# A change to a kernel

A Trainium2 kernel in raw Bass. Each change is traced through the code before it is run; then its result is given, and at the end why.

## The inputs

From the reference program:

~~~python
D_MODEL = 1024
BATCH = 1
SEQ = 256
DEPTH = 2
BLOCK_Q = 128
EPS = 1e-6
NEG = -1e30
D_FF = 2816
MLA_HEADS = 8
MLA_Q_RANK = 256
MLA_KV_RANK = 128
MLA_NOPE = 64
MLA_ROPE = 32
MLA_V = 64
ROPE_THETA = 10000.0
SWA_HEADS = 8
SWA_KV_HEADS = 2
SWA_HD = 64
SWA_WINDOW = 128
NSA_HEADS = 8
NSA_KV_HEADS = 2
NSA_HD = 64
NSA_CMP_LEN = 32
NSA_CMP_STRIDE = 16
NSA_CMP_HIDDEN = 128
NSA_SEL_LEN = 64
NSA_TOPK = 16
NSA_WINDOW = 512
NSA_FORCE = 1e4
DIFF_HEADS = 4
DIFF_HD = 64
N_BUCKETS = 32
MAX_DIST = 128
N_BIAS_HEADS = SWA_HEADS + NSA_HEADS + DIFF_HEADS
N_BRANCH = 4
BRANCH_W = 512
IN_COLS = sum(COL_SIZES)
N_MIXERS = 2
N_ATTN_LAYERS = (DEPTH + 1) // 2
N_RET_LAYERS = DEPTH // 2
NORM_EPS = 1e-6
N_NORMS = 6
DILATED_GROUPS = ((128, 1), (512, 4), (2048, 16))
N_GROUPS = len(DILATED_GROUPS)
H_A = 16
DH_A = 64
D_A = H_A * DH_A
ATTN_IN_COLS = N_GROUPS * 3 * D_A
BLK = 64
NEG_INF = -1e30
NUM_BUCKETS = 32
REL_MAX_DISTANCE = 1024
H_R = 4
DK_R = D_MODEL // H_R
D_V = H_R * DV_R
def setup_inputs(seed=0):
    out = dict(first_inputs(seed))
    for name, value in second_inputs(seed + 1).items():
        if name != "x":
            out[name + "_2"] = value
    return out
def setup_inputs(seed=0):
    import zlib
    import numpy as np
    out = dict(_drawn_inputs(seed))
    spreads = {}
    factors = {'mla_q_norm': 5.474, 'swa_sinks': 3.882}
    for name, (base, spread) in spreads.items():
        noise = np.random.default_rng([zlib.crc32(name.encode()), seed]).standard_normal(out[name].shape)
        drawn = base * np.exp(spread * noise) if base else spread * noise
        out[name] = jnp.asarray(drawn.astype(out[name].dtype))
    for name, factor in factors.items():
        out[name] = (out[name] * factor).astype(out[name].dtype)
    return out
~~~

## The kernel

This version passes the check below. Parts that the changes do not touch are left out, as marked.

~~~python
from contextlib import ExitStack
import math
import numpy as np
import concourse.bass as bass
from concourse import mybir
F32 = mybir.dt.float32
BF16 = mybir.dt.bfloat16
F32R = mybir.dt.float32r
ALU = mybir.AluOpType
ACT = mybir.ActivationFunctionType
AX_X = mybir.AxisListType.X
P = 128
# ... lines 13 to 126 left out
def build(nc, stream, x_rows, norm_gT_2, gains_2, table_2, pick_2, ret_const, decay, norm_gT, mla_gT, sinks, posT, lam, subln, table_1, consts, flip_dram, pick_1, out):
    ctx = ExitStack()
    with ctx:
        def sb(name, shape, dt=F32):
            return ctx.enter_context(nc.sbuf_tensor(name, shape, dt))
        def sem(name):
            return ctx.enter_context(nc.semaphore(name))
# ... lines 134 to 212 left out
        probs_sb = work_all[:, 0:768].rearrange("p (n c) -> p n c", n=2)
# ... lines 214 to 258 left out
        table_masked = sem("table_masked")
        vec_ready = sem("vec_ready")
        vec_copied = sem("vec_copied")
        vec_stored = sem("vec_stored")
        hankel_in = sem("hankel_in")
        bias_psum = sem("bias_psum")
        bias_ready = sem("bias_ready")
        filled = sem("filled")
        dve_chain = sem("dve_chain")
        h_in = sem("h_in")
        part_ready = sem("part_ready")
        h_ready = sem("h_ready")
        final_added = sem("final_added")
        h_squared = sem("h_squared")
        h_mean = sem("h_mean")
        r_ready = sem("r_ready")
        diag_ready = sem("diag_ready")
        row_psum = sem("row_psum")
        row_ready = sem("row_ready")
        perm_psum = sem("perm_psum")
        perm_ready = sem("perm_ready")
        y_squared = sem("y_squared")
        y_mean = sem("y_mean")
        ry_ready = sem("ry_ready")
        gu_scaled = sem("gu_scaled")
        down_hi = sem("down_hi")
        hi_back = sem("hi_back")
        lo_back = sem("lo_back")
        xT_ready = sem("xT_ready")
        uT_dve_ready = sem("uT_dve_ready")
        uT_act_ready = sem("uT_act_ready")
        gu_ready = sem("gu_ready")
        silu_ready = sem("silu_ready")
        prod_ready = sem("prod_ready")
        hid_hi_ready = sem("hid_hi_ready")
        hi_ready = sem("hi_ready")
        lo_ready = sem("lo_ready")
        hidden_ready = sem("hidden_ready")
        piece_ready = sem("piece_ready")
        piece_act_out = sem("piece_act_out")
        piece_dve_out = sem("piece_dve_out")
        mla_squares = sem("mla_squares")
        mla_mean = sem("mla_mean")
        mla_inv = sem("mla_inv")
        mla_normed = sem("mla_normed")
        mla_cT_psum = sem("mla_cT_psum")
        mla_cT = sem("mla_cT")
        mla_roped = sem("mla_roped")
        gains_in = sem("gains_in")
        params_2_in = sem("params_2_in")
        table_2_masked = sem("table_2_masked")
        vec_2_ready = sem("vec_2_ready")
        vec_2_copied = sem("vec_2_copied")
        vec_2_stored = sem("vec_2_stored")
        flip_2_in = sem("flip_2_in")
        hankel_2_in = [sem(f"hankel_2_in_{n}") for n in range(4)]
        head_scored = sem("head_scored")
        max_2_ready = sem("max_2_ready")
        scores_2 = sem("scores_2")
        exp_2_done = sem("exp_2_done")
        turned_2 = sem("turned_2")
        pT_2_ready = sem("pT_2_ready")
        out_2 = sem("out_2")
        stored_2 = sem("stored_2")
        ret_const_in = sem("ret_const_in")
        decay_exp = sem("decay_exp")
        decay_one_minus = sem("decay_one_minus")
        decay_ln = sem("decay_ln")
        decay_ready = sem("decay_ready")
        ret_rotated = sem("ret_rotated")
        ret_scores = sem("ret_scores")
        ret_exp = sem("ret_exp")
        ret_inner = sem("ret_inner")
        ret_y = sem("ret_y")
        ret_moments = sem("ret_moments")
        ret_inv = sem("ret_inv")
        ret_swish = sem("ret_swish")
        ret_head = sem("ret_head")
        gates_ready = sem("gates_ready")
        y_diff_ready = sem("y_diff_ready")
# ... lines 339 to 344 stand in the diff
        cmp_gelu = sem("cmp_gelu")
        cmp_kv = sem("cmp_kv")
        cmp_kv_out = sem("cmp_kv_out")
        cmp_spread = sem("cmp_spread")
        cmp_vB = sem("cmp_vB")
        cmp_scores = sem("cmp_scores")
        cmp_shifted = sem("cmp_shifted")
        cmp_exp = sem("cmp_exp")
        cmp_probs = sem("cmp_probs")
        cmp_pT_psum = sem("cmp_pT_psum")
        cmp_pT = sem("cmp_pT")
        lam_sums = sem("lam_sums")
        lam_exps = sem("lam_exps")
        scores_ready = sem("scores_ready")
        biased = sem("biased")
        negmax_ready = sem("negmax_ready")
        exp_done = sem("exp_done")
        probs_turned = sem("probs_turned")
        pT_ready = sem("pT_ready")
        attn_out = sem("attn_out")
        diff_sq = sem("diff_sq")
        diff_inv = sem("diff_inv")
        gb_ready = sem("gb_ready")
        gate_scaled = sem("gate_scaled")
        sig_ready = sem("sig_ready")
        merged = sem("merged")
        x_stored = sem("x_stored")
        block = ctx.enter_context(nc.Block())
        H_DMAS = 4
        PARAM_DMAS = 6
        def layer_slot(l):
            return l * C_LAYER
        def mix_slot(l):
            return l * C_LAYER + C_FFN
        C2 = DEPTH * C_LAYER
        MIX_2 = [C_DIL, C_RET]
        HEADS_2 = 16
        NU2 = HEADS_2 * TT
        def layer_slot_2(i):
            return C2 + i * (2 * C_FFN + C_DIL)
        PIECES_DIL = 2 * (N_T + TT * C_A + 8 + MLA_H)
        PIECES_RET = PIECES_DIL + 8 * 8 + 4
        RET_PIECES = ([("qk", t) for t in range(16)] + [("row", 0, n) for n in range(8)]
                      + [("row", 1, n) for n in range(8)]
                      + [("row", 2, n) for n in range(8)] + [("turn", 0, n) for n in range(2)]
                      + [("row", 3, n) for n in range(8)] + [("turn", 1, n) for n in range(2)]
                      + [("turn", 2, n) for n in range(2)] + [("turn", 3, n) for n in range(2)])
        def dilated_copy(g):
            n, bank = (g - PIECES_DIL) % 8, ps[:, 6 + g % 2, :]
            b = ((g - PIECES_DIL) // 8) % 2
            if n < 6:
                return qkD[:, b, n, :], bank[:, 0:SEQ], (HD ** -0.5 if n % 2 == 0 else 1.0)
            return vD[:, b, n - 6, :], bank[:, 0:A_COLS], n - 6
        def dilated_turn_copy(g):
            kp, bank = g - (PIECES_DIL + 64), ps[:, 6 + g % 2, :]
            return (mT_2[:, 2 * kp:2 * kp + 2, :].rearrange("p k (j r) -> p k r j", r=4),
                    bank.rearrange("p (k r j) -> p k r j", k=2, r=4), None)
        def retention_copy(g):
            what, bank = RET_PIECES[g - PIECES_RET], ps[:, 6 + g % 2, :]
            if what[0] == "qk":
                return qkT[:, what[1], :], bank[:, 0:SEQ], 1.0
            hh, n = what[1:]
            if what[0] == "turn":
                k = 4 * hh + 2 * n
                return yT_2[:, k:k + 2, :].rearrange("p k t -> p (k t)"), bank, None
            a, tt = n // 2, n % 2
            return (None, (hh, a, tt), bank)
        def retention_row_parts(hh, a, tt, bank):
            out, o = [], a * A_COLS
            while o < (a + 1) * A_COLS:
                end = min((a + 1) * A_COLS, 1024 if o < 1024 else 1536)
                src = bank[:, o - a * A_COLS:end - a * A_COLS]
                out.append((swish[hh % 2][:, tt, o:end] if o < 1024 else vH[hh % 2][:, tt, o - 1024:end - 1024], src))
                o = end
            return out
        def units():
            out = []
            for n in range(8):
                out.append(dict(kind="mla", k=QK_M, scale=QK_M ** -0.5, bias=20, head=n))
            for n in (0, 4, 1, 5, 2, 6, 3, 7):
                out.append(dict(kind="swa", k=HD, scale=HD ** -0.5, bias=n, head=n))
            for n in range(8):
                out.append(dict(kind="diff", k=HD, scale=HD ** -0.5, bias=16 + n // 2, head=n // 2, map=n % 2))
            for kind in ("sel", "win"):
                for n in (0, 4, 1, 5, 2, 6, 3, 7):
                    out.append(dict(kind=kind, k=HD, scale=HD ** -0.5, bias=8 + n, head=n))
            return out
        UNITS = units()
        NU = len(UNITS)
        PAIRS = NU // 2
        def jobs(t):
            return 1 if UNITS[2 * t]["kind"] == "diff" else 2
        JOBS_LAYER = sum(jobs(t) for t in range(PAIRS))
        def jobs_before(l, t):
            return l * JOBS_LAYER + sum(jobs(n) for n in range(t))
# ... lines 440 to 452 left out
        def pair_soft(l, t):
            return soft[:, (l * PAIRS + t) % 2, :, :, :]
# ... lines 455 to 602 left out
        def _(pe):
# ... lines 604 to 836 left out
            def turn(l, t):
# ... lines 838 to 849 left out
                for j in range(jobs(t - 1)):
                    n = jobs_before(l, t - 1) + j
                    pe.wait_ge(probs_normed, n + 1)
                    if l or t > 1:
                        pe.wait_ge(pT_ready, jobs_before(l, t - 1))
                    for b in range(3):
                        last = pe.transpose(ps[:, 2 + j, b * P:(b + 1) * P], probs_sb[:, j, b * P:(b + 1) * P], ident)
# ... lines 857 to 895 left out
            def attention(l):
                for t in range(STEPS):
                    if 1 <= t <= PAIRS:
                        turn(l, t)
                    if t < PAIRS:
# ... lines 901 to 910 left out
                    if 1 <= t <= PAIRS:
# ... lines 912 to 1176 left out
        def _(act):
            def take_high(c):
# ... lines 1179 to 1181 left out
                act.activation(split_part(c, high(c)), split_part(c, ring[:, c % NS, :]), ACT.Copy)\
                    .then_inc(hi_ready, 1)
            def take_high_back(c):
                act.wait_ge(ring_used, emptied_before(c))
                act.activation(high(c)[:, 2 * D:], ring[:, c % NS, 2 * D:], ACT.Copy).then_inc(hi_back, 1)
            def norm(p, gain, residues=False):
# ... lines 1188 to 1195 left out
                for k in range(KD):
                    act.wait_ge(xT_ready, 4 * p + k // 2 + 1)
                    dst, src = turned_places(uTh, k, turned_psum(p, k), residues)
                    act.activation(dst, src, ACT.Copy, scale=gain[:, k:k + 1]).then_inc(uT_act_ready, 1)
                square(1)
            def ffn(f, c0):
                def tile(g, i=None):
# ... lines 1203 to 1209 left out
                    act.activation(high(c)[:, 2 * D:3 * D], ring[:, c % NS, 2 * D:3 * D], ACT.Copy).then_inc(down_hi, 1)
# ... lines 1211 to 1213 left out
                    act.activation(hid_hi[:, g % 2, :], prod[:, g % 2, :], ACT.Copy).then_inc(hid_hi_ready, 1)
                    if c + 2 < N_SLOTS:
# ... lines 1216 to 1218 left out
                        act.activation(high(c)[:, 0:2 * D], ring[:, c % NS, 0:2 * D], ACT.Copy).then_inc(hi_ready, 1)
# ... lines 1220 to 1226 left out
            def square_outputs(q):
                for n in range(4):
                    act.wait_ge(part_ready, 4 * q + n + 1)
                    act.activation(ps[:, 4 + n, :], ps[:, n, :], ACT.Square, scale=D ** -0.5,
                                   accum_out=y_sq[:, n // 2, n % 2:n % 2 + 1]).then_inc(y_squared, 1)
            def copy_2(g, where):
# ... lines 1233 to 1236 left out
                if dst is None:
                    hh, a, tt = src
                    for dst, part in retention_row_parts(hh, a, tt, token):
                        last = act.activation(dst, part, ACT.Copy, scale=r_tok[:, tt:tt + 1])
                elif token is None:
                    last = act.activation(dst, src, ACT.Copy)
                else:
                    last = act.activation(dst, src, ACT.Copy, scale=r_tok[:, token:token + 1])
# ... lines 1245 to 1265 left out
            def retention(c0):
# ... lines 1267 to 1273 left out
                def decay(hh):
                    if hh:
                        act.wait_ge(ret_inner, hh)
                    for d in range(2):
                        last = act.activation(decays[:, d, :], rel[:, d, :], ACT.Exp,
                                              scale=lg[:, 4, 4 * d + hh:4 * d + hh + 1])
# ... lines 1280 to 1283 left out
                    s, v = piece_copied(PIECES_RET + RET_PIECES.index(("row", hh, 0)) + 6)
                    act.wait_ge(s, v)
                    act.activation(swish[hh % 2][:, :, :], swish[hh % 2][:, :, :], ACT.Silu).then_inc(ret_swish, 1)
                act.wait_ge(ret_const_in, 16)
                act.wait_ge(decay_ready, 1)
                copies(16)
                decay(0)
                copies(8)
                swishes(0)
                for hh in range(RH):
                    if hh:
                        act.wait_ge(ret_head, hh)
                    if hh + 1 < RH:
                        copies(8)
                        swishes(hh + 1)
                    if hh:
                        copies(2)
                    if hh + 1 < RH:
                        decay(hh + 1)
                copies(2)
            def copy_piece(l, what, n, place, scale=None):
                dst, src = place
                act.wait_ge(piece_ready, piece(l, what, n) + 1)
                if scale is None:
                    act.activation(dst, src, ACT.Copy).then_inc(piece_act_out, 1)
                else:
                    act.activation(dst, src, ACT.Copy, scale=scale).then_inc(piece_act_out, 1)
            def projections(l):
                c0 = mix_slot(l)
                def copy_rows(a):
                    for n in (2 * a, 2 * a + 1):
                        copy_piece(l, "row", n, row_place(n), r_tok[:, n % TT:n % TT + 1])
                copy_rows(0)
                act.wait_ge(*piece_copied(piece(l, "row", 1)))
                for tt in range(TT):
                    for j, (o, w) in enumerate(((0, 256), (256, 128))):
                        last = act.activation(xn[:, tt, o:o + w], row[:, tt, o:o + w], ACT.Square,
                                              accum_out=ssq[:, 2 * j + tt:2 * j + tt + 1])
                last.then_inc(mla_squares, 1)
                take_high(c0 + 2)
                copy_rows(1)
                take_high(c0 + 3)
                copy_rows(2)
                take_high(c0 + T_SLOTS[0])
                copy_rows(3)
                act.wait_ge(*piece_copied(piece(l, "row", 7)))
                act.activation(gates[:, :, :], row[:, :, ROW["gate"]:ROW["gate"] + 24], ACT.Tanh,
                               scale=0.5).then_inc(gates_ready, 1)
                if l == 0:
                    act.wait_ge(lam_sums, DEPTH)
                    for n in range(DEPTH):
                        last = act.activation(nlam[:, n, 0:2], nlam[:, n, 2:4], ACT.Exp)
                    last.then_inc(lam_exps, 1)
                take_high(c0 + T_SLOTS[1])
                take_high(c0 + T_SLOTS[2])
                take_high(c0 + T_SLOTS[3])
                for n in range(0, 8, 2):
                    copy_piece(l, "up", n, up_place(n))
                for n in range(0, 8, 2):
                    copy_piece(l, "head", n, head_place(n))
                take_high(c0 + T_SLOTS[4])
            def compress(l, t):
                if t == 1:
                    act.wait_ge(cmp_hidden, l + 1)
                    act.activation(hidC[:, 0, :], ps[:, 2, 0:2 * NC], ACT.Gelu_apprx_tanh)
                    act.activation(hidC[:, 1, :], ps[:, 3, 0:2 * NC], ACT.Gelu_apprx_tanh).then_inc(cmp_gelu, 1)
                elif t == 5:
                    act.wait_ge(cmp_shifted, l + 1)
                    act.activation(ce[:, :, :, :], cs[:, :, :, :], ACT.Exp).then_inc(cmp_exp, 1)
            def exps(l, t):
                if t or l:
                    act.wait_ge(probs_turned, jobs_before(l, t))
                s = pair_soft(l, t)
                for j, u in enumerate(UNITS[2 * t:2 * t + 2]):
                    a = l * NU + 2 * t + j
                    x, p = biased_sb[:, j, :], probs_sb[:, j, :]
                    act.wait_ge(negmax_ready, a + 1)
                    act.activation(p[:, 0:P], x[:, 0:P], ACT.Exp, bias=s[:, 1, j, 0:1], accum_out=s[:, 2, j, 0:1])
                    last = act.activation(p[:, P:3 * P], x[:, P:3 * P], ACT.Exp, bias=s[:, 1, j, 1:2],
                                          accum_out=s[:, 2, j, 1:2])
# ... lines 1364 to 1369 stand in the diff
                    if l or t:
                        act.wait_ge(attn_out, jobs_before(l, t))
                    act.activation(pT_sb[:, j, :], ps[:, 2 + j, 0:3 * P], ACT.Copy).then_inc(pT_ready, 1)
            def gate(l, m):
                g = gates_before(m)
                act.wait_ge(gate_scaled, 32 * l + g + 1)
                act.activation(gate_place(m), gate_in[:, g % 2, :], ACT.Tanh, scale=0.5).then_inc(sig_ready, 1)
            def copy_outputs(l, t):
                if branch_copy(t) is None:
                    return
                dst, src = branch_copy(t)
                act.wait_ge(attn_out, jobs_before(l, t + 1))
                act.activation(dst.rearrange("p f t -> p (f t)"), src, ACT.Copy).then_inc(branch_in, 1)
            def copy_diff(l):
                for fp in range(2):
                    act.wait_ge(diff_turned, 2 * l + fp + 1)
                    act.activation(yT[0][:, 2 * fp:2 * fp + 2, :].rearrange("p f t -> p (f t)"), ps[:, 2 + fp, :],
                                   ACT.Copy).then_inc(branch_in, 1)
            def attention(l):
                for t in range(STEPS):
                    if 1 <= t <= PAIRS:
                        copy_pT(l, t - 1)
                    if t and merge_at(2 * t - 1) is not None:
# ... lines 1393 to 1398 stand in the diff
                        take_high(mix_slot(l) + SPLIT_STEPS[t])
                    compress(l, t)
                    if merge_at(2 * t) is not None:
                        gate(l, merge_at(2 * t))
                    if t == 14:
                        copy_diff(l)
                gate(l, merge_at(2 * STEPS - 1))
            def decay_exponents():
                act.wait_ge(params_2_in, 16 * 3)
                act.activation(lg[:, 1, :], lg[:, 0, :], ACT.Exp).then_inc(decay_exp, 1)
                act.wait_ge(decay_one_minus, 1)
                act.activation(lg[:, 3, :], lg[:, 2, :], ACT.Ln).then_inc(decay_ln, 1)
            for c in range(2):
                take_high(c)
            for l in range(DEPTH):
                norm(3 * l + 0, norm_g[:, l, 0, :])
                ffn(2 * l, layer_slot(l))
                take_high_back(layer_slot(l) + C_FFN)
                norm(3 * l + 1, norm_g[:, l, 1, :])
                take_high_back(layer_slot(l) + C_FFN + 1)
                act.wait_ge(r_ready, 3 * l + 2)
                projections(l)
                attention(l)
                for j in range(2):
                    take_high(layer_slot(l + 1) - C_FFN + j)
                norm(3 * l + 2, norm_g[:, l, 2, :])
                ffn(2 * l + 1, layer_slot(l + 1) - C_FFN)
            for n in range(4):
                tt, cols = n // 2, slice(512 * (n % 2), 512 * (n % 2) + 512)
                act.wait_ge(final_added, n + 1)
                act.activation(xn[:, tt, cols], h[:, tt, cols], ACT.Square, scale=D ** -0.5,
                               accum_out=y_sq[:, tt, n % 2:n % 2 + 1]).then_inc(y_squared, 1)
            for i in range(DEPTH):
                norm(6 + 3 * i, norm_g2[:, i, 0, :])
                ffn(4 + 2 * i, layer_slot_2(i))
                take_high_back(layer_slot_2(i) + C_FFN)
                square_outputs(6 + 3 * i)
                norm(7 + 3 * i, norm_g2[:, i, 1, :], residues=i == 0)
                if i == 0:
                    dilated(layer_slot_2(i) + C_FFN)
                    decay_exponents()
                else:
                    act.wait_ge(r_ready, 7 + 3 * i + 1)
                    retention(layer_slot_2(i) + C_FFN)
                for j in range(2):
                    take_high(layer_slot_2(i) + C_FFN + MIX_2[i] + j)
                square_outputs(7 + 3 * i)
                norm(8 + 3 * i, norm_g2[:, i, 2, :])
                ffn(5 + 2 * i, layer_slot_2(i) + C_FFN + MIX_2[i])
                square_outputs(8 + 3 * i)
        @block.vector
        def _(dve):
            chain = [0]
            def link(ins):
                chain[0] += 1
                ins.then_inc(dve_chain, 1)
                dve.wait_ge(dve_chain, chain[0])
            def take_low(c):
                dve.wait_ge(hi_ready, SPLIT_INDEX[c] + 1)
                dve.tensor_tensor(split_part(c, ring_lo[:, c % NS, :]), split_part(c, ring[:, c % NS, :]),
                                  split_part(c, high(c).bitcast(F32)), ALU.subtract).then_inc(lo_ready, 1)
            def take_low_back(c):
                dve.wait_ge(hi_back, BACK_SLOTS.index(c) + 1)
                dve.tensor_tensor(ring_lo[:, c % NS, 2 * D:], ring[:, c % NS, 2 * D:],
                                  high(c)[:, 2 * D:].bitcast(F32), ALU.subtract).then_inc(lo_back, 1)
            def norm(p, gain, residues=False, backs=()):
                for k in range(KD):
                    dve.wait_ge(uT_act_ready, KD * p + (k // 2) * 2 + 2)
                    dst, src = turned_places(uTl, k, turned_psum(p, k), residues)
                    hi = uTh[:, k, :].bitcast(F32)
                    if residues:
                        hi = hi.rearrange("p (r j) -> p j r", r=4)
                    dve.scalar_tensor_tensor(dst, src, gain[:, k:k + 1], hi, ALU.mult,
                                             ALU.subtract).then_inc(uT_dve_ready, 1)
                for c in backs[:1]:
                    take_low_back(c)
                dve.wait_ge(h_squared, 2 * (p + 1))
                dve.tensor_scalar(h_sq[:, :], h_sq[:, :], 1.0 / D, EPS, ALU.mult, ALU.add).then_inc(h_mean, 1)
                dve.wait_ge(r_ready, p + 1)
                for tt in range(TT):
# ... lines 1479 to 1704 left out
            def projections(l):
# ... lines 1706 to 1757 left out
                dve.engine_nop().then_inc(mla_roped, 1)
# ... lines 1759 to 1774 left out
                                  ap=[parts, [1, CMP_LEN], [SEQ, 2], [CMP_STRIDE, NC]])
                dve.tensor_tensor(blk, windows, pos[:, l, :].rearrange("p (l a b) -> p l a b", a=1, b=1)
                                  .to_broadcast([P, CMP_LEN, 2, NC]), ALU.add).then_inc(blocks_ready, 1)
            def compress(l, t):
                r = 8 * NC
                cs16 = cs.rearrange("p t h c -> p (t h) c")
                ce16 = ce.rearrange("p t h c -> p (t h) c")
                if t == 2:
                    dve.wait_ge(cmp_kv, l + 1)
                    dve.tensor_copy(cmps[:, 0:2 * NC], ps[:, 2, 64:64 + 2 * NC])
                    dve.tensor_copy(vc[0:NC, :], ps[0:NC, 2, 128:256]).then_inc(cmp_kv_out, 1)
                elif t == 3:
                    dve.wait_ge(cmp_spread, l + 1)
                    spread = ps[0:r, 2, 256:384].rearrange("p (k g d) -> p k g d", k=2, g=1).to_broadcast([r, 2, 4, HD])
                    own = head_of_row.rearrange("p (k g d) -> p k g d", k=2, d=1).to_broadcast([r, 2, 4, HD])
                    dve.tensor_tensor(vB[0:r, :, :, :].rearrange("p g k d -> p k g d"), spread, own,
                                      ALU.mult).then_inc(cmp_vB, 1)
                elif t == 4:
                    dve.wait_ge(cmp_scores, l + 1)
                    for kv in range(2):
                        for tt in range(TT):
                            last = dve.scalar_tensor_tensor(
                                cs[:, tt, 4 * kv:4 * kv + 4, :],
                                ps[:, 2 + kv, tt * 4 * NC:(tt + 1) * 4 * NC].rearrange("p (h c) -> p h c", h=4),
                                HD ** -0.5, cmp_neg[:, tt:tt + 1, :].to_broadcast([P, 4, NC]), ALU.mult, ALU.add)
                    link(last)
                    link(dve.tensor_reduce(cden[:, 0, :], cs16, AX_X, ALU.max))
                    dve.tensor_tensor(cs16, cs16, cden[:, 0, :].unsqueeze(2).to_broadcast([P, 16, NC]),
                                      ALU.subtract).then_inc(cmp_shifted, 1)
                elif t == 6:
                    dve.wait_ge(cmp_exp, l + 1)
                    for tt in range(TT):
                        last = dve.tensor_tensor(ce[:, tt, :, :], ce[:, tt, :, :],
                                                 cmp_ok[:, tt:tt + 1, :].to_broadcast([P, 8, NC]), ALU.mult)
                    link(last)
                    link(dve.tensor_reduce(cden[:, 1, :], ce16, AX_X, ALU.add))
                    link(dve.scalar_tensor_tensor(cden[:, 0, :], cden[:, 1, :], 0.0, cden[:, 1, :], ALU.is_equal, ALU.add))
                    link(dve.reciprocal(cden[:, 2, :], cden[:, 0, :]))
                    link(dve.tensor_tensor(cden[:, 1, :].rearrange("p (t h) -> p t h", t=TT),
                                           cden[:, 2, :].rearrange("p (t h) -> p t h", t=TT),
                                           gates[:, :, 0:24:3], ALU.mult))
                    dve.tensor_tensor(ce16, ce16, cden[:, 1, :].unsqueeze(2).to_broadcast([P, 16, NC]),
                                      ALU.mult).then_inc(cmp_probs, 1)
                elif t == 7:
                    dve.wait_ge(cmp_pT_psum, l + 1)
                    dve.tensor_copy(pcT[0:r, :], ps[0:r, 2, 0:SEQ]).then_inc(cmp_pT, 1)
            def bias_max(l, t):
                soft_ = pair_soft(l, t)
                for j, u in enumerate(UNITS[2 * t:2 * t + 2]):
                    a, b = l * NU + 2 * t + j, u["bias"]
                    dve.wait_ge(scores_ready, a + 1)
                    if a >= 2:
                        dve.wait_ge(exp_done, a - 1)
                    x, s = biased_sb[:, j, :], soft_[:, :, j, :]
                    dve.tensor_tensor_reduce(x[:, 0:P], ps[:, j, 0:P], bias[:, b, P:SEQ], u["scale"], NEG, ALU.add, ALU.max,
                                             accum_out=s[:, 0, 0:1])
                    dve.tensor_tensor_reduce(x[:, P:3 * P], ps[:, j, P:3 * P], bias[:, b, :], u["scale"], NEG, ALU.add,
                                             ALU.max, accum_out=s[:, 0, 1:2]).then_inc(biased, 1)
                    dve.wait_ge(biased, a + 1)
                    floor = sink[:, l, u["head"]:u["head"] + 1] if u["kind"] == "swa" else NEG
                    dve.tensor_scalar(s[:, 1, :], s[:, 0, :], floor, -1.0, ALU.max, ALU.mult).then_inc(negmax_ready, 1)
            def normalise(l, t):
                u, s = UNITS[2 * t], pair_soft(l, t)
                den, c = s[:, 2, :, :], s[:, 0, :, :]
                dve.wait_ge(exp_done, l * NU + 2 * t + 2)
                if u["kind"] == "swa":
                    link(dve.tensor_tensor(den, den, s[:, 3, :, :], ALU.add))
                link(dve.reciprocal(c, den))
                if u["kind"] in ("sel", "win"):
                    o = 3 * u["head"] + (1 if u["kind"] == "sel" else 2)
                    link(dve.tensor_tensor(c, c, gates[:, :, o:o + 13:12].rearrange("p t h -> p h t"), ALU.mult))
                elif u["kind"] == "diff":
                    link(dve.tensor_scalar(c[:, 1, :], c[:, 1, :], nlam[:, l, 2:3], None, ALU.mult))
                    x, y = probs_sb[:, 0, :], probs_sb[:, 1, :]
                    parts = (slice(0, P), slice(P, 3 * P))
                    for tt in range(TT):
                        last = dve.tensor_scalar(y[:, parts[tt]], y[:, parts[tt]], c[:, 1, tt:tt + 1], None, ALU.mult)
                    link(last)
                    for tt in range(TT):
                        last = dve.scalar_tensor_tensor(x[:, parts[tt]], x[:, parts[tt]], c[:, 0, tt:tt + 1],
# ... lines 1855 to 1864 stand in the diff
                if part == 0:
                    dve.wait_ge(attn_out, jobs_before(l, 12))
                    link(dve.tensor_copy(yR[:, 3, :, :], ps[:, 4:4 + TT, :]))
                    dve.engine_nop().then_inc(diff_taken, 1)
                else:
                    link(dve.tensor_tensor(sq, y, y, ALU.mult))
                    link(dve.tensor_reduce(ssq[:, 0:8], sq, AX_X, ALU.add))
                    dve.tensor_scalar(ssq[:, 0:8], ssq[:, 0:8], 1.0 / P, EPS, ALU.mult, ALU.add).then_inc(diff_sq, 1)
                    dve.wait_ge(diff_inv, l + 1)
                    link(dve.tensor_tensor(y, y, rsq[:, 0:8].unsqueeze(2).to_broadcast([P, 8, P]), ALU.mult))
                    dve.scalar_tensor_tensor(y, y, 1.0 - lam_init(l), sub[:, l:l + 1, :].to_broadcast([P, 8, P]),
                                             ALU.mult, ALU.mult).then_inc(y_diff_ready, 1)
            def scale_gate(l, m):
                g = gates_before(m)
                dve.wait_ge(gb_ready, N_MERGE * l + m + 1)
                if 32 * l + g >= 2:
                    dve.wait_ge(sig_ready, 32 * l + g - 1)
                dve.tensor_tensor(gate_in[:, g % 2, :], ps[:, 7 - m % 2, 0:SEQ], r_row[:, :],
                                  ALU.mult).then_inc(gate_scaled, 1)
            def add_branch(l, m):
                b, ct, gate, _, _, _ = merge_parts(m)
                n = 32 * l + branches_before(m)
                if gate:
                    dve.wait_ge(sig_ready, 32 * l + gates_before(m) + 1)
                else:
                    dve.wait_ge(gb_ready, N_MERGE * l + m + 1)
                    dve.wait_ge(sig_ready, 32 * (l + 1))
                x = ps[:, 7 - m % 2, SEQ:2 * SEQ]
                if b == 0:
                    dve.scalar_tensor_tensor(mT[:, ct, :], gate_place(m), 1.0, x, ALU.add, ALU.mult).then_inc(merged, 1)
                else:
                    link(dve.scalar_tensor_tensor(gated[m % 2], gate_place(m), 1.0, x, ALU.add, ALU.mult))
                    dve.wait_ge(merged, n)
                    dve.tensor_tensor(mT[:, ct, :], mT[:, ct, :], gated[m % 2], ALU.add).then_inc(merged, 1)
            def attention(l):
                def empty(i):
                    if tile_at(i) is not None:
                        copy_tile(l, tile_at(i))
                    else:
                        scale_gate(l, merge_at(i))
                def add(i):
                    if merge_at(i) is not None and merge_parts(merge_at(i))[3]:
                        add_branch(l, merge_at(i))
                for t in range(STEPS):
                    if t:
                        empty(2 * t - 1)
                    if t == 13:
                        diff_norm(l, 0)
                    if t < PAIRS:
                        bias_max(l, t)
                    if t:
                        add(2 * t - 1)
                    if t < PAIRS:
                        normalise(l, t)
                    if t == 13:
                        diff_norm(l, 1)
                    if t in SPLIT_STEPS:
                        take_low(mix_slot(l) + SPLIT_STEPS[t])
                    empty(2 * t)
                    compress(l, t)
                    add(2 * t)
                empty(2 * STEPS - 1)
                for m in range(32, N_MERGE):
                    add_branch(l, m)
            def decay_rates():
                dve.wait_ge(decay_exp, 1)
                link(dve.tensor_scalar(lg[:, 2, :], lg[:, 1, :], -1.0, 1.0, ALU.mult, ALU.add))
                dve.tensor_scalar(lg[:, 4, :], lg[:, 2, :], -1.0, 1.0, ALU.mult, ALU.add).then_inc(decay_one_minus, 1)
                dve.wait_ge(decay_one_minus, 1)
                link(dve.tensor_scalar(lg[:, 0, :], lg[:, 4, :], 1e-30, None, ALU.max))
                link(dve.reciprocal(lg[:, 4, :], lg[:, 0, :]))
                link(dve.tensor_tensor(lg[:, 0, :], lg[:, 4, :], lg[:, 1, :], ALU.mult))
                dve.wait_ge(decay_ln, 1)
                dve.tensor_tensor(lg[:, 4, :], lg[:, 0, :], lg[:, 3, :], ALU.mult).then_inc(decay_ready, 1)
            dve.memset(zero_bf[:, :], 0.0).then_inc(filled, 1)
            dve.memset(half_neg[:, :], -0.5).then_inc(filled, 1)
            dve.memset(ones[:, :], 1.0).then_inc(filled, 1)
            dve.memset(table_sb[:, 20:21][0:32], 0.0)
            dve.memset(qkT[32:33, 4, 0:21], NEG).then_inc(table_masked, 1)
            dve.wait_ge(vec_ready, 1)
# ... lines 1945 to 2213 left out
~~~

## The check

Each version is built for the chip and then run in the instruction-level simulator with its race detector on. The run must end, and the outputs must be finite and agree with the reference within bounds. A version can fail by a data race, a semaphore race, a deadlock, NaN or inf, wrong values, a read of memory that it has not written, or a refusal by the build. The simulator fills memory that was never written with NaN and refuses most reads of bytes that still belong to an earlier tile.

## Change 1, to the kernel above

~~~diff
--- before.py
+++ after.py
@@ -339,6 +339,7 @@
         diff_taken = sem("diff_taken")
         diff_turned = sem("diff_turned")
         probs_normed = sem("probs_normed")
+        factors_ready = sem("factors_ready")
         branch_in = sem("branch_in")
         blocks_ready = sem("blocks_ready")
         cmp_hidden = sem("cmp_hidden")
@@ -1364,6 +1365,15 @@
                     if u["kind"] == "swa":
                         last = act.activation(s[:, 3, j, :], s[:, 1, j, :], ACT.Exp, bias=sink[:, l, u["head"]:u["head"] + 1])
                     last.then_inc(exp_done, 1)
+            def normalise(l, t):
+                if jobs(t) == 1:
+                    return
+                act.wait_ge(factors_ready, l * (PAIRS - 4) + (t if t < 8 else t - 4) + 1)
+                c = pair_soft(l, t)[:, 0, :, :]
+                for j in range(2):
+                    p = probs_sb[:, j, :]
+                    act.activation(p[:, 0:P], p[:, 0:P], ACT.Copy, scale=c[:, j, 0:1])
+                    act.activation(p[:, P:3 * P], p[:, P:3 * P], ACT.Copy, scale=c[:, j, 1:2]).then_inc(probs_normed, 1)
             def copy_pT(l, t):
                 for j in range(jobs(t)):
                     act.wait_ge(probs_turned, jobs_before(l, t) + j + 1)
@@ -1393,6 +1403,7 @@
                         gate(l, merge_at(2 * t - 1))
                     if t < PAIRS:
                         exps(l, t)
+                        normalise(l, t)
                     if t >= 2:
                         copy_outputs(l, t - 2)
                     if t in SPLIT_STEPS:
@@ -1855,10 +1866,7 @@
                                                         y[:, parts[tt]], ALU.mult, ALU.add)
                     last.then_inc(probs_normed, 1)
                     return
-                for j in range(2):
-                    p = probs_sb[:, j, :]
-                    dve.tensor_scalar(p[:, 0:P], p[:, 0:P], c[:, j, 0:1], None, ALU.mult)
-                    dve.tensor_scalar(p[:, P:3 * P], p[:, P:3 * P], c[:, j, 1:2], None, ALU.mult).then_inc(probs_normed, 1)
+                dve.engine_nop().then_inc(factors_ready, 1)
             def diff_norm(l, part):
                 y = yR[:, 3, :, :].rearrange("p t (h d) -> p (t h) d", h=4)
                 sq = out_tmp.rearrange("p t (h d) -> p (t h) d", h=4)
~~~

### Trace

1. The hunks, in order.
- Hunk 1 adds the semaphore `factors_ready`.
- Hunk 2 adds the ACT helper `normalise(l, t)`. It reads `soft[:, parity, 0]`, rescales `probs_sb[:, j, :]` in place and increments `probs_normed` twice. Diff pairs return early.
- Hunk 3 calls it after `exps(l, t)`.
- Hunk 4 removes four DVE `tensor_scalar` instructions and their two `probs_normed` increments, and puts `dve.engine_nop().then_inc(factors_ready, 1)` there.

2. Is the wait value right? `UNITS` has 40 entries, so `PAIRS` is 20: mla 0–3, swa 4–7, diff 8–11, sel 12–15, win 16–19. DVE reaches the nop for 16 pairs, because the diff arm ends in `return`. ACT waits 1 at l=0, t=0; 8 at t=7; 9 at t=12 (12-4+1); 16 at t=19. At l=1, t=0 it waits 17, and at t=19 it waits 32. `PAIRS - 4` is 16, so the counts agree. The semaphore has one incrementing engine.

3. Are the factors complete when the nop fires? For mla, `link(dve.reciprocal(c, den))` waits on its own completion. For sel and win the gate multiply into `c` is also linked. For swa the sink addition is linked ahead of the reciprocal. The nop follows those waits, and it is an engine instruction, so ACT reads finished factors.

4. Are the exponentials complete before ACT rereads `p`? An ACT queue order alone would not establish data visibility. Here DVE waits `exp_done >= l * NU + 2 * t + 2`, which is 2 at the first pair, 26 at t=12 and 80 at the last pair of layer 1. The final increment is attached to the last exponential of the second unit. ACT then waits on `factors_ready`, so the return path covers the writes to both slots. For swa the last instruction is the sink exponential, issued after both probability writes on a strict FIFO engine.

5. Can DVE overwrite `c` while ACT reads it? The parity slot returns at pair t+2, where `bias_max` writes `s[:, 0]`. With a = l*NU+2t+4 for j=0, it waits `exp_done >= a - 1`, or 2t+3 within layer 0. That needs the first unit of `exps(t+1)`, which ACT runs after `normalise(t)`. At the layer edge, l=1, t=0 waits 39, past the read for pair 18; l=1, t=1 waits 41, past pair 19. The ACT FIFO and this wait close it.

6. `probs_normed` now has two incrementing engines. Can their increments swap?
- Pairs 0–7 raise it to 16 from ACT. DVE's increment for pair 8 needs `exps(8)`, which first waits `probs_turned >= 16`. PE turns those jobs only after `pe.wait_ge(probs_normed, n + 1)` up to 16.
- Diff pairs 8–11 bring it to 20. ACT's `exps(12)` waits `probs_turned >= 20`, which needs DVE's twentieth increment seen by PE.
- At the layer edge both sides are ACT, and `jobs_before(1, 0)` is 36 = 32 + 4.
Every handover is ordered through PE.

7. Does PE read both halves scaled? The increment sits on the `P:3 * P` activation, after the `0:P` one in ACT's FIFO. The next overwrite of `p`, in `exps(t+1)`, waits `probs_turned` for all jobs of pair t. Both directions are covered.

8. Deadlock: ACT now stalls at step t until DVE `normalise(t)`.
- Ahead of it DVE runs `empty(2t-1)` and `bias_max(t)`, both already needed by `exps(t)`.
- `add(2t-1)` on a gated branch waits for a `sig_ready` value given by ACT's `gate(2t-1)`, issued before `exps(t)`.
- DVE's `take_low`, `empty(2t)` and `compress` come after `normalise(t)`, so a need there for ACT's later `take_high`, copies or gates is no cycle.
- At t=13, `diff_norm(l, 0)` waits `attn_out` for pairs through 11, ahead of `bias_max(13)`; `diff_norm(l, 1)` follows the nop.
- PE's turn of pair t needs ACT's increments at step t; `copy_pT(t)` comes at step t+1.
The bodies of `copy_tile` and the PE step are left out, but DVE's tile copy before the nop precedes `bias_max` and so was already a prerequisite of `exps(t)`. No cycle appears.

9. Legality and value. ACT may read and write SBUF, and the Trainium skill's ScalarE page gives `func(scale * in + bias)` in fp32 with a per-partition scale operand. The same form, `ACT.Copy` with `scale=r_tok[...]`, is present. Each `c[:, j, 0:1]` is one column, matched to row tile 0 or 1 as before. Input and output views coincide exactly. No PSUM access is added. One semaphore is added; the total cannot be formed from the printed lines.

10. No fault is found. The riskiest new access is ACT's read of `c` against DVE's reuse two pairs later; `dve.wait_ge(exp_done, a - 1)` closes it. The shared `probs_normed` is next, closed by `act.wait_ge(probs_turned, jobs_before(l, t))`. The forecast is a pass, with slight doubt over left-out lines.

Verdict before the run: it passes the check (chance of passing: 90 in 100).

### Result

The version passed the check. It also gave the right result on a Trainium2 chip.

## Why change 1 passed

A near version deadlocked:

~~~text
DeadlockException: Deadlock detected!
simulate(): machine quiescent with 17 timeline(s) still parked — deadlock:
  core 0 I-12649: parked on SemWait { wait: SyncWait { sync_type: semaphore, id: 193, ant_name: Some("factors_ready"), wait_mode: sem_ge_imm, wait_value: Some(13), wait_reg: None }, receive_overhead_ns: 8 }
  core 0 I-15542: parked on SemWait { wait: SyncWait { sync_type: semaphore, id: 142, ant_name: Some("hi_ready"), wait_mode: sem_ge_imm, wait_value: Some(41), wait_reg: None }, receive_overhead_ns: 7 }
[cut]
~~~

From that version to this one:

~~~diff
--- before.py
+++ after.py
@@ -1369,5 +1369,5 @@
                 if jobs(t) == 1:
                     return
-                act.wait_ge(factors_ready, l * PAIRS + t + 1)
+                act.wait_ge(factors_ready, l * (PAIRS - 4) + (t if t < 8 else t - 4) + 1)
                 c = pair_soft(l, t)[:, 0, :, :]
                 for j in range(2):
~~~

The rule comes from the code: ACT's wait value must equal the number of `factors_ready` increments DVE has made by that pair. DVE makes one per pair except the diff pairs 8 to 11, whose arm ends in `return` before `dve.engine_nop().then_inc(factors_ready, 1)`. That gives 16 increments per layer. The line `act.wait_ge(factors_ready, l * (PAIRS - 4) + (t if t < 8 else t - 4) + 1)` asks for 8 at t=7, 9 at t=12, 16 at t=19, and 17 at the next layer's t=0.

The near version asked for `l * PAIRS + t + 1`. That is right through t=7, then 13 at t=12, where DVE has made only 8 + 1 = 9. DVE's next increment needs `exps` of pair 13, which ACT issues after the wait. The message shows this wait parked at `wait_value: Some(13)`. The `hi_ready` wait for 41 is likely downstream: ACT makes those increments and is stuck.

The other risk, ACT rereading its own `p` and reading DVE's `c`, is closed by DVE's `exp_done` wait, the linked factor operations, and `dve.wait_ge(exp_done, a - 1)` before the parity slot is rewritten. ACT's strict FIFO, stated by the Trainium skill, carries that last one.

The trace in hindsight. The forecast was right. Step 2 decided it: its 8, 9, 16, 17 and 32 all recount correctly, and it is the count the near version got wrong. Steps 4 to 6 also recount: `exp_done` 2, 26 and 80; reuse waits 39 and 41; job totals 16, 20 and 36. Step 10 ranked the reuse of `c` as riskiest, though the near miss lay in the wait value that step 2 had closed. Step 8 rested partly on the left-out bodies of `copy_tile` and the PE step, and steps 6 and 7 on the left-out increment of `probs_turned`; step 9 left the semaphore total open. The pass settles the build and simulator doubts for these, and the separate chip run gave the right result.

To carry over. When work moves to another engine behind a new semaphore and some iterations return before the increment, count the increments actually made and compare them with the wait value at the first iteration after the skipped ones and at the next layer.
